# A change to a kernel

A Trainium2 kernel in Tile. Each change is traced through the code before it is run; then its result is given, and at the end why.

## The inputs

From the reference program:

~~~python
D_MODEL = 1024
BATCH = 1
SEQ = 1024
DEPTH = 1
CHUNK = 64
CONV_CH = D_MODEL // 2
CONV_WIDTH = 31
RET_HEADS = 8
RET_DV = (D_MODEL // 2) // RET_HEADS
RET_DK = RET_DV // 2
D_MIX = CONV_CH + RET_HEADS * RET_DV
N_MEM = 256
XATTN_HEADS = 4
XATTN_HEAD_DIM = D_MODEL // XATTN_HEADS
D_FF = 4 * D_MODEL
ROPE_BASE = 10000.0
EPS = 1e-6
IN_SPLITS = (CONV_CH, CONV_CH, RET_HEADS * RET_DK, RET_HEADS * RET_DK, RET_HEADS * RET_DV, RET_HEADS * RET_DV)
D_IN = sum(IN_SPLITS)
GRID_W = 64
CTX_LEN = 256
N_HEADS = 8
N_KV_HEADS = 2
HEAD_DIM = 64
GQA_GROUP = N_HEADS // N_KV_HEADS
ATT_WIDTH = N_HEADS * HEAD_DIM
KV_WIDTH = N_KV_HEADS * HEAD_DIM
CONV_WIDTH_2 = D_MODEL - ATT_WIDTH
CONV_GROUPS = 8
CONV_K = 3
WINDOW = 128
BLOCK = 128
ROPE_THETA = 10000.0
N_EXPERTS = 16
EC_CAPACITY_FACTOR = 2
D_EXPERT = 1024
IN_WIDTH = ATT_WIDTH + 2 * KV_WIDTH + 3 * CONV_WIDTH_2
_drawn_inputs = setup_inputs
def setup_inputs(seed=0):
    out = dict(first_inputs(seed))
    for name, value in second_inputs(seed + 1).items():
        if name != "x":
            out[name + "_2"] = value
    return out
def setup_inputs(seed=0):
    import zlib
    import numpy as np
    out = dict(_drawn_inputs(seed))
    spreads = {}
    factors = {'norm_mix_w': 2.868,
     'conv_b': 3.204,
     'conv_ln_w': 5.297,
     'conv_ln_b': 6.616,
     'ret_gn_w': 6.232,
     'norm_xattn_w': 8.0,
     'norm_mem_w': 8.0,
     'norm_mlp_w': 3.073,
     'ctx_2': 3.867,
     'b_ada_2': 4.615,
     'sink_2': 8.0,
     'g_ffn_2': 3.066}
    for name, (base, spread) in spreads.items():
        noise = np.random.default_rng([zlib.crc32(name.encode()), seed]).standard_normal(out[name].shape)
        drawn = base * np.exp(spread * noise) if base else spread * noise
        out[name] = __import__('jax').numpy.asarray(drawn.astype(out[name].dtype))
    for name, factor in factors.items():
        out[name] = (out[name] * factor).astype(out[name].dtype)
    return out
~~~

## The kernel

This version passes the check below. Parts that the changes do not touch are left out, as marked.

~~~python
import math
from contextlib import ExitStack
import numpy as np
import concourse.bass as bass
import concourse.tile as tile
from concourse import mybir
from concourse._compat import with_exitstack
F32 = mybir.dt.float32
F32R = mybir.dt.float32r
BF = mybir.dt.bfloat16
I32 = mybir.dt.int32
U32 = mybir.dt.uint32
AF = mybir.ActivationFunctionType
OP = mybir.AluOpType
AX = mybir.AxisListType
EPS = 1e-6
MLP_CHUNKS = [2, 2] + [4] * 7
D = 1024
S = 1024
HALF = 512
NEG = -1.0e30
INV_FREQ = [1.0, 0.5623413324356079, 0.3162277638912201, 0.17782793939113617,
            0.10000000149011612, 0.05623413249850273, 0.03162277489900589,
            0.017782794311642647, 0.009999999776482582, 0.005623413249850273,
            0.003162277629598975, 0.0017782794311642647, 0.0010000000474974513,
            0.000562341301701963, 0.0003162277571391314, 0.00017782794020604342]
@with_exitstack
def tile_kernel(ctx: ExitStack, tc: tile.TileContext, d, out, stop=None, dbg=None):
    nc = tc.nc
    pe, act, dve, pool = nc.tensor, nc.scalar, nc.vector, nc.gpsimd
    cst = ctx.enter_context(tc.tile_pool(name="cst", bufs=1))
    ty = ctx.enter_context(tc.tile_pool(name="ty", bufs=1))
    sb = ctx.enter_context(tc.tile_pool(name="sb", bufs=1))
    psum = ExitStack()
    ps = [psum.enter_context(tc.tile_pool(name="psA", bufs=1, space=bass.MemoryType.PSUM))]
    def new_psum(name):
        psum.close()
        ps[0] = psum.enter_context(tc.tile_pool(name=name, bufs=1, space=bass.MemoryType.PSUM))
    ctx.callback(psum.close)
    dr = ctx.enter_context(tc.tile_pool(name="dr", bufs=1, space=bass.MemoryType.DRAM))
    cnt = [0]
    def nm(s):
        cnt[0] += 1
        return f"{s}_{cnt[0]}"
    def R(i, shape, dt=F32, name="r"):
        return sb.tile(shape, dt, tag=f"R{i}", bufs=1, name=nm(name))
    def T(i, shape, dt=F32, name="t"):
        return sb.tile(shape, dt, tag=f"T{i}", bufs=1, name=nm(name))
    def B(i, name="b"):
        return ps[0].tile([128, 512], F32, tag=f"B{i}", bufs=1, name=nm(name))
    class Ring:
        def __init__(self, items):
            self.items, self.n = list(items), 0
        def __call__(self):
            self.n += 1
            return self.items[(self.n - 1) % len(self.items)]
    tn = {}
    ty.tile([128, 72], F32, name="pad")
    def tiny(shape, role=None, ring=32):
        n = tn.get(role, 0)
        tn[role] = n + 1
        return ty.tile(shape, F32, tag=f"y{role or ''}{n % ring}", bufs=1, name=nm("y"))
    cst.tile([128, 16], F32, name="pad")
    ident = cst.tile([128, 128], F32, name="ident")
    with tc.high_priority(offset=3900):
        nc.sync.dma_start(ident, d["ident"])
    small = cst.tile([128, 216], F32, name="small")
    with tc.high_priority(offset=3890):
        nc.sync.dma_start(small, d["small"])
    kc = cst.tile([128, 40], F32, name="kc")
# ... lines 71 to 80 left out
    invf = kc[:, 22:38]
    def bcast(t, src, n):
        nc.sync.dma_start(t, bass.AP(tensor=src.tensor, offset=src.offset, ap=[[0, 128], [1, n]]))
        return t
    def bc(i, src, n=1024):
        return bcast(R(i, [128, n], name="bc"), src, n)
    def split(hi, lo, src):
        act.activation(hi, src, AF.Copy)
        dve.tensor_sub(lo, src, hi.bitcast(F32))
    raw_ring = [Ring([("raw", i) for i in range(3)])]
    w_ring = [Ring(range(5))]
    def raw_unit(src):
        pre, i = raw_ring[0]()
        raw = sb.tile([128, 1024], F32, tag=f"{pre}{i}", bufs=1, name=nm("raw"))
        nc.sync.dma_start(raw, src)
        return raw
    def wunits(src, i0, n, ahead=1500):
        res = []
        with tc.high_priority(offset=ahead):
            for u in range(i0, i0 + n):
                raw = raw_unit(src[u])
                w = sb.tile([128, 2, 1024], F32R, tag=f"W{w_ring[0]()}", bufs=1, name=nm("w"))
                split(w[:, 0, :], w[:, 1, :], raw)
                res.append(w)
        return res
    def mm3(out_, l, r, first, last):
        pe.matmul(out_, l[0], r[0], start=first, stop=False)
        pe.matmul(out_, l[0], r[1], start=False, stop=False)
        pe.matmul(out_, l[1], r[0], start=False, stop=last)
    def tm_part(p, lhs, units, k0, first, last):
        n = 2 * len(units)
        for k in range(n):
            w = units[k // 2]
            o = (k % 2) * 512
            mm3(p, lhs(k0 + k), (w[:, 0, o:o + 512], w[:, 1, o:o + 512]), first and k == 0, last and k == n - 1)
    def tm_block(p, lhs, units):
        tm_part(p, lhs, units, 0, True, True)
    def fm_block(p, unit, rhs, n=512):
        for k in range(8):
            mm3(p[:, :n], (unit[:, 0, k * 128:(k + 1) * 128], unit[:, 1, k * 128:(k + 1) * 128]),
                rhs(k), k == 0, k == 7)
    def rsqrt_of(ss, scale, n=1, eps=EPS):
        v = tiny([128, n])
        dve.tensor_scalar(v, ss, scale, eps, op0=OP.mult, op1=OP.add)
        s = tiny([128, n])
        act.activation(s, v, AF.Sqrt)
# ... lines 127 to 130 left out
        dve.tensor_mul(a, a, v)
        dve.tensor_scalar(a, a, -0.5, 1.5, op0=OP.mult, op1=OP.add)
        r2 = tiny([128, n])
        dve.tensor_mul(r2, r, a)
        return r2
    junk = cst.tile([128, 1024], BF, name="junk")
    def sumsq(x):
        ss = tiny([128, 1])
        act.activation(junk, x, AF.Square, accum_out=ss)
        return ss
    def row_rstd(x):
        return rsqrt_of(sumsq(x), 1.0 / D)
    def unit_rows(x):
        dve.tensor_scalar(x, x, row_rstd(x), None, op0=OP.mult)
        return x
    junk2 = T(6, [128, 1024], BF, name="junk2")
    def unit_tiles(xs):
        n = len(xs)
        ss = tiny([128, n])
        for j, x in enumerate(xs):
            if j % 2 == 0:
                act.activation(junk, x, AF.Square, accum_out=ss[:, j:j + 1])
            else:
                dve.tensor_tensor_reduce(out=junk2, in0=x, in1=x, op0=OP.mult, op1=OP.add, scale=1.0, scalar=0.0,
                                         accum_out=ss[:, j:j + 1])
        r = rsqrt_of(ss, 1.0 / D, n)
        for j, x in enumerate(xs):
            if j % 2 == 0:
                dve.tensor_scalar(x, x, r[:, j:j + 1], None, op0=OP.mult)
            else:
                act.activation(x, x, AF.Copy, scale=r[:, j:j + 1])
        return xs
    def scaled(dst, x, r, gain):
        dve.scalar_tensor_tensor(dst, x, r, gain, op0=OP.mult, op1=OP.mult)
        return dst
    tmod = Ring([4, 5, 7])
    def evac_split(hi, lo, p, gain=None, shift=None):
# ... lines 168 to 170 left out
        elif shift is None:
            act.activation(hi, p, AF.Copy, scale=gain)
            dve.scalar_tensor_tensor(lo, p, gain, hi.bitcast(F32), op0=OP.mult, op1=OP.subtract)
        else:
            n = p.shape[-1]
            f = T(tmod(), [128, n], name="mod")
# ... lines 177 to 179 left out
    def col(c, k):
        return None if c is None else c[:, k:k + 1]
    def to_fm(xs, regs, banks, name="hT", gain=None, shift=None):
        res = []
        for k, reg in enumerate(regs):
            p = B(banks(), "ptT")
            for j, x in enumerate(xs):
                pe.transpose(p[:, j * 128:(j + 1) * 128], x[:, k * 128:(k + 1) * 128], ident)
            h = R(reg, [128, 2, 512], F32R, name=name)
            evac_split(h[:, 0, :], h[:, 1, :], p, col(gain, k), col(shift, k))
            res.append(h)
        return res
    def fm_pairs(xs, regs, banks, gain, shift=None):
        res = []
        for kp in range(4):
            p = B(banks(), "ptP")
            for kk in range(2):
                for j, x in enumerate(xs):
                    o = kk * 256 + j * 128
                    k = 2 * kp + kk
# ... lines 200 to 202 left out
            for kk in range(2):
                k = 2 * kp + kk
                evac_split(h[:, kk, 0, :], h[:, kk, 1, :], p3[:, kk, :], col(gain, k), col(shift, k))
            res.append(h)
        return res
    def pair_rhs(hP, sl):
        def f(k):
            h = hP[k // 2]
            return (h[:, k % 2, 0, sl], h[:, k % 2, 1, sl])
        return f
    def fm_one(x, regs, banks, parts=(0, 1), res=None, gain=None, shift=None):
        res = {} if res is None else res
        for kp in parts:
            p = B(banks(), "pt1")
# ... lines 217 to 220 left out
            if gain is None:
                evac_split(h[:, 0, :], h[:, 1, :], p)
            else:
                f = T(tmod(), [128, 512], name="mod")
                for kk in range(4):
# ... lines 226 to 230 left out
        def f(k):
            h = res[k // 4]
            o = (k % 4) * 128
            return (h[:, 0, o:o + 128], h[:, 1, o:o + 128])
        return f, res
    def tile_of(hT, t):
        half, j = divmod(t, 4)
        def f(k):
            h = hT[half][k]
            return (h[:, 0, j * 128:(j + 1) * 128], h[:, 1, j * 128:(j + 1) * 128])
        return f
    def half_of(hT, half):
        def f(k):
            h = hT[half][k]
            return (h[:, 0, :], h[:, 1, :])
        return f
    def rows(t, n=1):
        return slice(t * 128, (t + n) * 128)
    def dbg_store(name, ap, src):
        if dbg is not None and name in dbg:
            nc.gpsimd.dma_start(dbg[name][ap], src)
    def load(t, src):
        nc.sync.dma_start(t, src)
        return t
    def store(dst, t):
        nc.sync.dma_start(dst, t)
    def dram(shape, name, dt=F32):
        return dr.tile(shape, dt, name=name)
    H = {0: list(range(0, 8)), 1: list(range(8, 16))}
# ... lines 260 to 263 left out
    warm = tiny([128, 1])
    with tc.high_priority(offset=4500):
        dve.memset(warm, 1.0)
        act.activation(warm, warm, AF.Sqrt)
    for half in range(2):
        with tc.high_priority(offset=4000 if half == 0 else 0):
            xs = [load(R([17, 18, 19, 20, 24, 25, 26, 27][half * 4 + j], [128, 1024], name="x"), x_d[rows(half * 4 + j), :])
                  for j in range(4)]
# ... lines 272 to 274 left out
    pos_i = cst.tile([128, 8], I32, name="pos_i")
    load(pos_i, d["positions"])
    posf = cst.tile([128, 8], F32, name="posf")
# ... lines 278 to 282 left out
    TWO_PI = 2 * math.pi
# ... lines 284 to 286 left out
    MAGIC = 12582912.0
    def turns(k, a, unit):
        dve.tensor_scalar(k, a, 1.0 / (TWO_PI * unit), MAGIC, op0=OP.mult, op1=OP.add)
        dve.tensor_scalar(k, k, MAGIC, unit, op0=OP.subtract, op1=OP.mult)
    def less(a, k, c):
        dve.scalar_tensor_tensor(a, k, -c, a, op0=OP.mult, op1=OP.add)
    turns(k1, ang, 1024.0)
    less(ang, k1, C1)
# ... lines 295 to 299 left out
    less(ang, k2, C3)
    dve.tensor_scalar(a2_, ang, math.pi / 2, None, op0=OP.add)
    turns(k2, a2_, 1.0)
    less(a2_, k2, C1)
# ... lines 304 to 313 left out
    for c in range(4):
        ub, ua = wunits(d["w_in_fm"], 2 * c, 2)
        for half in range(2):
            sl = slice(half * HALF, (half + 1) * HALF)
            p = B(pm(), "cb")
            fm_block(p, ub, half_of(hT, half))
            sg = T(tr(), [128, 512], name="sg")
            act.activation(sg, p, AF.Sigmoid)
            p = B(pm(), "ca")
            fm_block(p, ua, half_of(hT, half))
            uh = T(tr2(), [128, 512], name="uh")
            dve.tensor_mul(uh, p, sg)
            store(u_d[c][:, sl], uh)
    with tc.high_priority(offset=-3000):
        for c in range(4):
            uc = load(R(17 + c % 2, [128, 1024], name="u"), u_d[c])
            yc = R(19 + c % 2, [128, 1024], name="y")
            dve.tensor_scalar(yc, uc, convw[:, c, 30:31], convb[:, c:c + 1], op0=OP.mult, op1=OP.add)
            for s in range(1, 31):
                dve.scalar_tensor_tensor(yc[:, s:], uc[:, :1024 - s], convw[:, c, 30 - s:31 - s], yc[:, s:],
                                         op0=OP.mult, op1=OP.add)
            store(y_d[c], yc)
    qr_d = [dram([128, 2, 512], f"qr_{t}") for t in range(8)]
    v_d = [dram([128, 512], f"v_{t}") for t in range(8)]
    yr_d = [dram([128, 512], f"yr_{t}") for t in range(8)]
    uni = wunits(d["w_in_tm"], 4, 4)
    for t in range(8):
        p = B(pm(), "qk")
        tm_block(p, tile_of(hT, t), uni)
        r2 = T(tr(), [128, 512], name="qkr")
        dst = r2.rearrange("p (g h f) -> p g h f", g=16, h=2)
        pv = p.rearrange("p (g h f) -> p (g h) f", g=16, h=2)
        A = T(4 + 2 * (t % 2), [128, 512], name="rotA")
# ... lines 347 to 351 left out
        A = A.rearrange("p (g h f) -> p g h f", g=16, h=2)
# ... lines 353 to 355 left out
        store(qr_d[t][:, 0, :], r2)
    uni = wunits(d["w_in_tm"], 8, 4)
    pv_ring = Ring([0, 1])
    uv = uni
    def v_tile(t):
        p = B(pv_ring(), "v")
        tm_block(p, tile_of(hT, t), uv)
        r2 = T(tr2(), [128, 512], name="vt")
        act.activation(r2, p, AF.Copy)
        store(v_d[t], r2)
    M = load(R(21, [128, 8, 128], name="M"), d["decay"].rearrange("p (h i) -> p h i", h=8))
# ... lines 367 to 370 left out
    def retention(t):
        if t == 0:
            dve.memset(qbd, 0.0)
            qkTs.append(R(6, [128, 2, 512], name="qkT"))
            dve.memset(kvm, 0.0)
        qr = load(R(4 + t % 2, [128, 2, 512], name="qr"), qr_d[t])
# ... lines 377 to 383 left out
        for hh in range(4):
            hs = slice(32 * hh, 32 * hh + 32)
            act.activation(qbd[hs, :, hh, :], p[hs, 0:256].rearrange("p (b i) -> p b i", b=2), AF.Copy)
        PT = []
        for b in range(2):
            p = B(3 + b, "sc")
            pe.matmul(p, qkT[:, (2 + b) * 128:(3 + b) * 128], qbd[:, b].rearrange("p h i -> p (h i)"), start=True, stop=True)
            pf = T(2 + b, [128, 512], name="pf")
            dve.tensor_mul(pf, p, M[:, 4 * b:4 * b + 4, :].rearrange("p h i -> p (h i)"))
            PT.append(pf)
        yF = T(4, [128, 4, 128], name="yF")
        for b in range(2):
            p = B(3 + b, "yin")
            for q in range(2):
                ps_ = slice(q * 256, (q + 1) * 256)
                pe.matmul(p[:, ps_], vt[:, rows(2 * b + q)], PT[b][:, ps_], start=True, stop=True)
            pv = p.rearrange("p (q h i) -> p q h i", q=2, h=2)
            for r in range(2):
# ... lines 402 to 407 left out
        if t > 0:
            px = B(5, "yx")
            for b in range(2):
                ss = slice(b * 256, (b + 1) * 256)
                pe.matmul(px[:, ss], qkT[:, rows(b)], St[:, ss], start=True, stop=True)
            yx = T(6, [128, 8, 64], name="yx")
            dve.tensor_mul(yx, px.rearrange("p (h e) -> p h e", h=8), xi[:, :, None].to_broadcast([128, 8, 64]))
            dve.tensor_add(yt, p3, yx)
        else:
            dve.tensor_copy(yt, p3)
        if t < 7:
# ... lines 419 to 423 left out
            for b in range(2):
                vs = slice(b * 256, (b + 1) * 256)
                pe.matmul(p[:, vs], kzf[:, rows(b)], vt[:, vs], start=True, stop=True)
            p4 = p.rearrange("p (b h e) -> p b h e", b=2, h=4)
            for hh in range(4):
                hs = slice(32 * hh, 32 * hh + 32)
                act.activation(kvm[hs, :, hh, :], p4[hs, :, hh, :], AF.Copy)
            if t == 0:
                dve.tensor_copy(St, kvm.rearrange("p b h e -> p (b h e)"))
            else:
                for b in range(2):
                    vs = slice(b * 256, (b + 1) * 256)
                    dve.scalar_tensor_tensor(St[:, vs], St[:, vs], g128[:, b:b + 1], kvm[:, b].rearrange("p h e -> p (h e)"),
                                             op0=OP.mult, op1=OP.add)
        st = tiny([128, 8, 6], "bst", 1)
        with tc.high_priority(offset=200):
            mv = tiny([128, 8, 2], "bmv", 2)
            for h in range(8):
# ... lines 442 to 450 left out
    for t in range(8):
        v_tile(t)
    ug = wunits(d["w_in_tm"], 0, 4)
    def rg_tile(t):
        p = B(pv_ring(), "rg")
        tm_block(p, tile_of(hT, t), ug)
        r2 = T(tr2(), [128, 512], name="rg")
        act.activation(r2, p, AF.Silu)
        store(qr_d[t][:, 1, :], r2)
# ... lines 460 to 466 left out
    H = {0: [0, 1, 2, 3, 8, 9, 10, 11], 1: [4, 5, 6, 7, 12, 13, 14, 15]}
    ptl = Ring([6, 7])
    zr = Ring([0, 1, 2, 3])
    def merged_ret(half):
        yr = [R(17 + 2 * half + i, [128, 2, 512], name="yr") for i in range(2)]
        for j in range(4):
            load(yr[j // 2][:, j % 2, :], yr_d[half * 4 + j])
        return to_fm([yr[j // 2][:, j % 2, :] for j in range(4)], H[half][:4], ptl, name="mT", gain=g_ret)
    def merged_conv(half):
        hs = slice(half * HALF, (half + 1) * HALF)
        yh = [R(17 + i, [128, 2, 512], name="yh") for i in range(2)]
        for c in range(4):
            load(yh[c // 2][:, c % 2, :], y_d[c][:, hs])
        zs = []
        for j in range(4):
# ... lines 482 to 490 left out
            dve.tensor_scalar(z, p, mv[:, 0:1], r, op0=OP.subtract, op1=OP.mult)
            zs.append(z)
        con = []
        for c in range(4):
# ... lines 495 to 499 left out
            m = R(H[half][4 + c], [128, 2, 512], F32R, name="mT")
            split(m[:, 0, :], m[:, 1, :], f)
            con.append(m)
        return con
    con = [merged_conv(half) for half in range(2)]
# ... lines 505 to 507 left out
    for h in range(4):
        uni = wunits(d["xk_fm"], 2 * h, 2)
        p = B(pmem(), "km")
        for b in range(2):
            fm_block(p[:, b * 256:(b + 1) * 256], uni[b], pair_rhs(memT, slice(0, 256)), n=256)
        kt = R(24 + h, [128, 2, 512], F32R, name="Kt")
        evac_split(kt[:, 0, :], kt[:, 1, :], p)
        Kt.append(kt)
    for nb in range(2):
        uni = wunits(d["xv_tm"], 4 * nb, 4)
        for j in range(2):
            p = B(pmem(), "vm")
            tm_block(p, pair_rhs(memT, rows(j)), uni)
            vt = R(28 + 2 * nb + j, [128, 2, 512], F32R, name="Vt")
            evac_split(vt[:, 0, :], vt[:, 1, :], p)
            Vt[j, nb] = vt
    ret.append(merged_ret(1))
    mT = {half: con[half] + ret[half] for half in range(2)}
    hxT = Ring([4, 5, 6, 7])
    def add_out(src, units_src, act_T, tiles, dst_d, name, hxr):
        for nb in range(2):
            uni = wunits(units_src, 4 * nb, 4)
            cs = slice(nb * 512, (nb + 1) * 512)
            for t in tiles:
                x = load(hxr(), src[rows(t), cs])
                p = B(pm(), "wo")
                tm_block(p, tile_of(act_T, t), uni)
                dve.tensor_add(x, p, x)
                store(dst_d[rows(t), cs], x)
                dbg_store(name, (rows(t), cs), x)
    def hx_place():
        return T(hxT(), [128, 512], name="hx")
    def normed(src, half, g, regs, hregs, name):
        xs = []
        for j in range(4):
            x = load(R(regs[j], [128, 1024], name="hin"), src[rows(half * 4 + j), :])
            xs.append(unit_rows(x))
        return to_fm(xs, hregs, pt, name=name, gain=g)
    h1_d = dram([1024, 1024], "h1_d")
    h2_d = dram([1024, 1024], "h2_d")
    HIN = [17, 18, 19, 20]
# ... lines 549 to 553 left out
    def xattn(half):
        oT = []
        for h in range(4):
            uni = wunits(d["xq_fm"], 2 * h, 2)
            qT = []
            for b in range(2):
                p = B(pm(), "q")
                fm_block(p, uni[b], half_of(hq, half))
                q = R([16, 22][b], [128, 2, 512], F32R, name="qT")
                evac_split(q[:, 0, :], q[:, 1, :], p)
                qT.append(q)
            Ps = []
            for jp in range(2):
                p = B(pt(), "sc")
                for jj in range(2):
                    js = rows(2 * jp + jj)
                    for b in range(2):
                        ks = slice(b * 256, (b + 1) * 256)
                        mm3(p[:, jj * 256:(jj + 1) * 256], (qT[b][:, 0, js], qT[b][:, 1, js]),
                            (Kt[h][:, 0, ks], Kt[h][:, 1, ks]), b == 0, b == 1)
                mx = tiny([128, 2])
# ... lines 575 to 578 left out
                P = T(Pring(), [128, 2, 256], name="P")
# ... lines 580 to 585 left out
                for jj in range(2):
                    dve.tensor_scalar(P[:, jj, :], P[:, jj, :], rs[:, jj:jj + 1], None, op0=OP.mult)
                    Ps.append(P[:, jj, :])
            PT = []
            for m in range(2):
                p = B(pt(), "PT")
                for j in range(4):
                    pe.transpose(p[:, rows(j)], Ps[j][:, rows(m)], ident)
                pr = R([21, 23][m], [128, 2, 512], F32R, name="PT")
                evac_split(pr[:, 0, :], pr[:, 1, :], p)
                PT.append(pr)
            for b in range(2):
                p = B(pm(), "o")
                nb, c0 = divmod(h * 256 + b * 128, 512)
                for m in range(2):
                    vt = Vt[m, nb]
                    mm3(p, (vt[:, 0, c0:c0 + 128], vt[:, 1, c0:c0 + 128]), (PT[m][:, 0, :], PT[m][:, 1, :]),
                        m == 0, m == 1)
                o = R(H[1][2 * h + b], [128, 2, 512], F32R, name="oT")
                evac_split(o[:, 0, :], o[:, 1, :], p)
                oT.append(o)
        return {half: oT}
    oT = xattn(0)
    hq[1] = normed(h1_d, 1, g_x, HIN, H[0], "hq")
    add_out(h1_d, d["xo_tm"], oT, range(4), h2_d, "h2", hx_place)
    oT = xattn(1)
    hm = {}
    hm[0] = normed(h2_d, 0, g_mlp, HIN, H[0], "hm")
    add_out(h1_d, d["xo_tm"], oT, range(4, 8), h2_d, "h2", hx_place)
    hm[1] = normed(h2_d, 1, g_mlp, HIN, H[1], "hm")
    acc = [load(R(24 + t, [128, 1024], name="acc"), h2_d[rows(t), :]) for t in range(8)]
    mod_d = dram([4, 1024], "mod_d")
    mws = T(8, [128, 512], name="mws")
    mjunk = mws[:, 0:256].bitcast(BF)
    mpart = mws[:, 256:384].rearrange("p (h n) -> p h n", h=2)
    crow = {}
    for o in range(2):
        for h in range(2):
            c = bcast(T(4 + 2 * o + h, [128, 512], name="crow"), d["c_rows"][o, h * 512:(h + 1) * 512], 512)
            act.activation(c, c, AF.Silu)
            crow[o, h] = c
    def mod_blocks(b0, n):
        for b in range(b0, b0 + n):
            raw = load(R(32, [128, 1024], name="wada"), d["w_ada"][b])
            for o in range(2 if b < 16 else 1):
                for h in range(2):
                    dve.tensor_tensor_reduce(out=mjunk, in0=raw[:, h * 512:(h + 1) * 512], in1=crow[o, h],
                                             op0=OP.mult, op1=OP.add, scale=1.0, scalar=0.0,
                                             accum_out=mpart[:, h, 48 * o + b:48 * o + b + 1])
    rr = Ring([0, 1])
    rv = Ring([2, 3])
    UT = {0: [16, 21, 22, 23], 1: [17, 18, 19, 20]}
    ch0 = 0
    for ch, fbs in enumerate(MLP_CHUNKS):
        uT = {0: [], 1: []}
        for fb in range(fbs):
            uni = wunits(d["up_fm"], ch0 + fb, 1)
            for half in range(2):
                p = B(pm(), "up")
                fm_block(p, uni[0], half_of(hm, half))
                r = T(rr(), [128, 512], name="relu")
                act.activation(r, p, AF.Relu)
                v = T(rv(), [128, 512], name="sq")
                act.activation(v, r, AF.Square)
                ut = R(UT[half][fb], [128, 2, 512], F32R, name="uT")
                dve.tensor_copy(ut[:, 0, :], v)
                dve.tensor_sub(ut[:, 1, :], v, ut[:, 0, :].bitcast(F32))
                uT[half].append(ut)
        nu = fbs // 2
        if ch < 8:
            order = [(nb, t) for nb in range(2) for t in range(8)]
        else:
            order = [(nb, t) for t in range(8) for nb in range(2)]
        uni = {}
        for nb, t in order:
            if nb not in uni:
                uni[nb] = wunits(d["down_tm"], ch0 + nb * nu, nu)
            sl = slice(nb * 512, (nb + 1) * 512)
            p = B(pm(), "dn")
            tm_block(p, tile_of(uT, t), uni[nb])
            dve.tensor_add(acc[t][:, sl], p, acc[t][:, sl])
        ch0 += fbs
        if 1 <= ch < 7:
            mod_blocks(8 * ch - 8, 8)
    def row_bc(i, r):
        return bc(i, mod_d[r - 2:r - 1, :])
    def gain_of(i, src, r, tmp):
        a = row_bc(i, r)
        g = bc(tmp, src)
        dve.scalar_tensor_tensor(a, a, 1.0, g, op0=OP.add, op1=OP.mult)
        return a
    wf = bc(32, d["norm_f_w"])
    modT = cst.tile([128, 64], F32, name="modT")
    bcol = load(T(5, [128, 64], name="bcol"), d["b_col"])
    dve.tensor_add(modT, mpart[:, 0, :], mpart[:, 1, :])
    dve.tensor_add(modT, modT, bcol)
    a1, ca1, a2c = (cst.tile([128, 8], F32, name=n) for n in ("a1", "ca1", "a2c"))
    for a, o, g in ((a1, 8, g_mix), (ca1, 56, g_mix), (a2c, 32, g_ffn)):
        dve.scalar_tensor_tensor(a, modT[:, o:o + 8], 1.0, g, op0=OP.add, op1=OP.mult)
    sh1, csh, sh2c = modT[:, 0:8], modT[:, 48:56], modT[:, 24:32]
    p = B(pt(), "modT")
    pe.transpose(p[:32, 0:128], modT[:, 16:48], ident)
    mrow = T(6, [32, 128], name="mrow")
    act.activation(mrow, p[:32, 0:128], AF.Copy)
    store(mod_d.rearrange("r (k p) -> (r k) p", k=8), mrow)
    x2_d = dram([1024, 1024], "x2_d")
    hT2 = {}
    Z = [4, 5, 6, 7, 16, 17, 18, 19]
    zs = []
    for t in range(8):
        x = acc[t]
        dbg_store("h3", (rows(t), slice(0, 1024)), x)
        s1 = sumsq(x)
        dve.tensor_mul(x, x, wf)
        s2 = sumsq(x)
        r = rsqrt_of(s1, 1.0 / D)
        q2 = tiny([128, 1])
        dve.tensor_mul(q2, r, r)
        dve.tensor_mul(q2, q2, s2)
        r2 = rsqrt_of(q2, 1.0 / D)
        r3 = tiny([128, 1])
        dve.tensor_mul(r3, r, r2)
        z = R(Z[t], [128, 1024], name="z")
        dve.tensor_scalar(z, x, r3, None, op0=OP.mult)
        act.activation(x, x, AF.Copy, scale=r)
        store(x2_d[rows(t), :], x)
        zs.append(z)
    cx = [unit_rows(load(R(12 + j, [128, 1024], name="ctx"), d["ctx"][rows(j), :])) for j in range(2)]
    hT2[0] = to_fm(zs[:4], H[0], pt, name="hT2", gain=a1, shift=sh1)
    rope = load(T(8, [128, 2, 8, 32], name="rope"), d["rope"].rearrange("p (c t f) -> p c t f", c=2, t=8))
    def rotate(dst, p, nh, t):
        pv = p.rearrange("p (g f) -> p g f", f=32)
        A = T(2, [128, nh * 64], name="rA")
# ... lines 719 to 723 left out
        A = A.rearrange("p (h x f) -> p h x f", h=nh, x=2)
# ... lines 725 to 728 left out
    kvn = [0]
    def kv_tile(lhs, uni, t, kdst, vdst):
        kvn[0] += 1
        p = B(pm(), "kv")
        for k in range(8):
            w = uni[k // 4]
            o = (k % 4) * 256
            mm3(p[:, :256], lhs(k), (w[:, 0, o:o + 256], w[:, 1, o:o + 256]), k == 0, k == 7)
        wk = T(kvn[0] % 2, [128, 512], F32R, name="kd")
        kr = T(6, [128, 128], name="kr")
        if t is not None:
            rotate(kr, p[:, 0:128], 2, t)
        else:
            act.activation(kr, p[:, 0:128], AF.Copy)
        kd = wk.rearrange("p (h l i e) -> p h l i e", h=2, l=2, i=2)
# ... lines 744 to 753 left out
        pv = p[:, 128:256].rearrange("p (h e) -> p h e", h=2)
        with tc.high_priority(offset=100):
            evac_split(v2[:, :, 0, :], v2[:, :, 1, :], pv)
    K2 = [R(24 + i, [128, 1024], F32R, name="K2") for i in range(4)]
    K2c = R(22, [128, 4, 256], F32R, name="K2c")
    V2 = [R(i, [128, 4, 256], F32R, name="V2") for i in (23, 20, 21)]
    q_d = [dram([128, 512], f"q_{t}") for t in range(8)]
    def kv_latent(t, uni):
        kv_tile(tile_of(hT2, t), uni, t, [K2[i][:, rows(t)] for i in range(4)], V2[1 + t // 4][:, t % 4, :])
    def q_tile(t, uni):
        p = B(pm(), "q2")
        tm_block(p, tile_of(hT2, t), uni)
        qr = T(t % 2, [128, 512], name="qr")
        rotate(qr, p, 8, t)
        store(q_d[t], qr)
    ukv = wunits(d["w_in2_kv"], 0, 2)
    for t in range(4):
        kv_latent(t, ukv)
# ... lines 772 to 774 left out
    hT2[1] = to_fm(zs[4:], H[1], pt, name="hT2", gain=a1, shift=sh1)
    uq = wunits(d["w_in2_q"], 0, 4)
    for t in range(8):
        q_tile(t, uq)
    ukv = wunits(d["w_in2_kv"], 0, 2)
    for t in range(4, 8):
        kv_latent(t, ukv)
    sink8 = cst.tile([128, 8], F32, name="sink8")
    bcast(sink8, d["sink"], 8)
    nsink = cst.tile([128, 8], F32, name="nsink")
# ... lines 785 to 791 left out
    PO = Ring([5])
    PTB = Ring([6, 7])
    pT = Ring([(0, 1), (2, 3)])
    w_ring[0] = Ring(range(4))
    PW = sb.tile([128, 3, 640], F32, tag="W4", bufs=1, name="PW")
    def p_place(kv, i):
        if kv == 0:
            return R(28 + i, [128, 640], name="P2")
        return R(18, [128, 640], name="P2") if i == 3 else PW[:, i, :]
    def attention(t):
        qt = load(T(6, [128, 512], name="qt"), q_d[t])
# ... lines 803 to 807 left out
        for r in range(2):
            src = p4[64 * r:64 * r + 64, :, :]
            act.activation(qT[0:64, :, r, :], src, AF.Copy)
            dve.tensor_sub(qT[64:128, :, r, :], src, qT[0:64, :, r, :].bitcast(F32))
        qT = qT.rearrange("p h r i -> p (h r) i")
        lo, hi = max(t - 1, 0), min(t + 1, 7)
        nl = (hi - lo + 1) * 128
        m0 = 0 if t > 0 else 128
        for kv in range(2):
            Pl = []
            for hp in range(2):
# ... lines 819 to 821 left out
                for jj in range(2):
                    h = h0 + jj
                    s2 = ps[0].tile([128, 1024], F32, tag=f"D{jj}", bufs=1, name=nm("s2"))
                    pc, pl, sc = s2[:, 256:512], s2[:, 512:512 + nl], s2[:, 256:512 + nl]
                    pe.matmul(pl, identr, wmr[:, m0:m0 + nl], start=True, stop=False)
                    for l in range(2):
                        pe.matmul(pl, qT[:, h, :], K2[2 * kv + l][:, lo * 128:lo * 128 + nl],
                                  start=False, stop=(l == 1))
                    for l in range(2):
                        pe.matmul(pc, qT[:, h, :], K2c[:, 2 * kv + l, :], start=(l == 0), stop=(l == 1))
                    mx = tiny([128, 1])
                    with tc.high_priority(offset=1000):
                        dve.tensor_reduce(mx, sc, axis=AX.X, op=OP.max)
                        dve.scalar_tensor_tensor(nmx[:, jj:jj + 1], mx, -0.125, nsink[:, h:h + 1], op0=OP.mult, op1=OP.min)
                    P = p_place(kv, 2 * hp + jj)
                    act.activation(P[:, :256 + nl], sc, AF.Exp, bias=nmx[:, jj:jj + 1], scale=0.125,
                                   accum_out=sm[:, 0, jj:jj + 1])
                    Pl.append(P)
                dve.tensor_add(sm[:, 2, :], sink8[:, h0:h0 + 2], nmx)
                act.activation(sm[:, 1, :], sm[:, 2, :], AF.Exp)
# ... lines 842 to 844 left out
                for jj in range(2):
                    P = Pl[2 * hp + jj]
# ... lines 847 to 849 left out
            for kb in range(nkb):
# ... lines 851 to 855 left out
                evac_split(ph, pl_, p)
                vt = kb if kb < 2 else 4 + lo + kb - 2
                vv = V2[vt // 4][:, vt % 4, kv * 128:(kv + 1) * 128]
                last = kb == nkb - 1
                if last:
                    pe.matmul(po[:64, :], vv[:, :64], pl_, start=False, stop=False)
                pe.matmul(po, vv, ph, start=(kb == 0), stop=last)
                if not last:
                    pe.matmul(po[:64, :], vv[:, :64], pl_, start=False, stop=False)
            cor = T(4, [128, 512], name="cor")
            act.activation(cor[64:128, :], po[64:128, :], AF.Copy)
# ... lines 867 to 874 left out
    for c in range(4):
        uni = wunits(d["w_in2_fm"], 3 * c, 3)
        uc = R(16, [128, 1024], name="u2")
        yc = R(17, [128, 1024], name="y2")
        for half in range(2):
            sl = slice(half * HALF, (half + 1) * HALF)
            g = T(8, [128, 512], name="cg")
            p = B(pmc(), "cg")
            fm_block(p, uni[0], half_of(hT2, half))
            with tc.high_priority(offset=2000):
                act.activation(g, p, AF.Copy)
            p = B(pmc(), "hv")
            fm_block(p, uni[1], half_of(hT2, half))
            with tc.high_priority(offset=2000):
                dve.tensor_mul(uc[:, sl], p, g)
        with tc.high_priority(offset=2000):
            dve.tensor_scalar(yc, uc, convw2[:, c, 1:2], None, op0=OP.mult)
            dve.scalar_tensor_tensor(yc[:, 1:], uc[:, :1023], convw2[:, c, 0:1], yc[:, 1:], op0=OP.mult, op1=OP.add)
            dve.scalar_tensor_tensor(yc[:, :1023], uc[:, 1:], convw2[:, c, 2:3], yc[:, :1023], op0=OP.mult, op1=OP.add)
        c_d[c] = dram([128, 1024], f"c_{c}")
        for half in range(2):
            sl = slice(half * HALF, (half + 1) * HALF)
            p = B(pmc(), "bg")
            fm_block(p, uni[2], half_of(hT2, half))
            with tc.high_priority(offset=2000):
                dve.tensor_mul(yc[:, sl], p, yc[:, sl])
            store(c_d[c][:, sl], yc[:, sl])
    w_ring[0] = Ring(range(5))
    new_psum("psC")
    gt1 = row_bc(16, 2)
# ... lines 905 to 915 left out
    lbias = cst.tile([128, 16], F32, name="lbias")
# ... lines 917 to 940 left out
    def mixed(half):
        m2 = []
        for kp in range(4):
            f = R(mfr(), [128, 2, 512], name="mf")
            for i in range(2):
                k = 2 * kp + i
                load(f[:, i, :], at_d[half][rows(k), :] if k < 4 else c_d[k - 4][:, half * 512:(half + 1) * 512])
            for i in range(2):
                m = R(H[half][2 * kp + i], [128, 2, 512], F32R, name="m2")
                split(m[:, 0, :], m[:, 1, :], f[:, i, :])
                m2.append(m)
        m2 = {half: m2}
        hx = [load(R(24 + 4 * half + j, [128, 1024], name="x2"), x2_d[rows(half * 4 + j), :]) for j in range(4)]
        af = aff[:, :, 32 * half:32 * half + 16]
        for nb in range(2):
            uni = wunits(d["w_out2_tm"], 4 * nb, 4)
            for j in range(4):
                t = half * 4 + j
                x = hx[j]
                p = B(pw(), "wo2")
                tm_block(p, tile_of(m2, t), uni)
                sl = slice(nb * 512, (nb + 1) * 512)
                g = T(gtr(), [128, 512], name="gated")
                dve.tensor_mul(g, p, gt1[:, sl])
                dve.tensor_add(x[:, sl], g, x[:, sl])
                if nb == 0:
                    continue
# ... lines 968 to 976 left out
                if t < 7:
                    r = row_rstd(x)
                else:
                    ss = tiny([128, 1])
                    dve.tensor_tensor_reduce(out=junk3, in0=x, in1=x, op0=OP.mult, op1=OP.add, scale=1.0,
                                             scalar=0.0, accum_out=ss)
                    r = rsqrt_of(ss, 1.0 / D)
                store(x3_d[rows(t), :], x)
                dbg_store("x3", (rows(t), slice(0, 1024)), x)
                dve.scalar_tensor_tensor(af[:, j, :], pl[:, :16], r, lbias, op0=OP.mult, op1=OP.add)
                if t >= 6:
                    late.append((t, x, r))
                    continue
                scaled(x, x, r, a2)
# ... lines 991 to 996 left out
        sm = tiny([128, 4])
        dve.tensor_reduce(sm, af, axis=AX.X, op=OP.add)
        dve.reciprocal(sm, sm)
        dve.tensor_mul(af, af, sm[:, :, None].to_broadcast([128, 4, 16]))
# ... lines 1001 to 1007 left out
    G, Iu, If = top[:, 0, :], top[:, 1, :].bitcast(U32), top[:, 2, :]
    Gr = top[:, 3, :]
    dve.memset(top[:, 2:4, :], 0.0)
    src = p[:48, :]
    for r in range(16):
        sl = slice(8 * r, 8 * r + 8)
        dve.max(G[:, sl], src)
        dve.max_index(Iu[:, sl], G[:, sl], src)
        if r < 15:
            dve.match_replace(out=aT, in_to_replace=G[:, sl], in_values=src, imm_value=-1.0)
            src = aT
    for a in late:
        late_rows(*a)
    act.activation(Gr[0:16, :], G[0:16, :], AF.Copy)
    act.activation(Gr[32:48, :], G[32:48, ::-1], AF.Copy)
    dve.tensor_copy(If[0:16, :], Iu[0:16, :])
    dve.tensor_scalar(If[32:48, :], Iu[32:48, ::-1], 512.0, None, op0=OP.add)
    gi = T(0, [128, 6, 16], name="gi")
    p = B(4, "GT")
# ... lines 1027 to 1030 left out
    GT = cst.tile([128, 16], F32, name="GT")
    IT = cst.tile([128, 16], U32, name="IT")
# ... lines 1033 to 1040 left out
    PTB = Ring([6, 7])
# ... lines 1042 to 1045 left out
    def gather(e):
        xs = R(28, [128, 1024], name="xs")
        nc.gpsimd.indirect_dma_start(out=xs, out_offset=None, in_=hf_d,
                                     in_offset=bass.IndirectOffsetOnAxis(ap=IT[:, e:e + 1], axis=0))
        xT[e] = fm_one(xs, [29, 30], PTB)[0]
    gather(0)
    for e in range(16):
# ... lines 1053 to 1055 left out
        for nb in range(2):
            sl = slice(nb * 512, (nb + 1) * 512)
            if e + nb:
                ua = wunits(d["experts"], e * 24 + nb * 8, 4)
            else:
                with tc.issue_after(it_ins.ins):
                    ua = wunits(d["experts"], 0, 4)
# ... lines 1063 to 1080 left out
        for nb in range(2):
# ... lines 1082 to 1087 left out
    sq = tiny([128, 1])
# ... lines 1089 to 1094 left out
    for t4 in (0, 4):
# ... lines 1096 to 1102 left out
    with tc.high_priority(offset=1500):
        ss = tiny([128, 2])
        for nb in range(2):
# ... lines 1106 to 1113 left out
def _tm(W, cols):
    K = W.shape[0]
    res = []
    for c0 in cols:
        b = W[:, c0:c0 + 512].reshape(K // 256, 2, 128, 512)
        res.append(np.transpose(b, (0, 2, 1, 3)).reshape(K // 256, 128, 1024))
    return np.ascontiguousarray(np.concatenate(res, 0))
def _fm(W, cols):
    res = []
    for c0 in cols:
        b = W[:, c0:c0 + 128].reshape(-1, 8, 128, 128)
        res.append(np.transpose(b, (0, 2, 1, 3)).reshape(-1, 128, 1024))
    return np.ascontiguousarray(np.concatenate(res, 0))
def _colp(v):
    return np.ascontiguousarray(v.reshape(-1, 128).T)
def _constants():
# ... lines 1130 to 1144 left out
    same = (j // 64) == (i // 64)
    M = np.zeros((128, 8, 128), np.float64)
# ... lines 1147 to 1149 left out
    col = np.tile(np.arange(64), 16).astype(np.float32)
# ... lines 1151 to 1160 left out
def layout(inputs):
# ... lines 1162 to 1185 left out
    W = f["w_in"]
# ... lines 1187 to 1195 left out
    chunks, r0 = [], 0
    for fbs in MLP_CHUNKS:
# ... lines 1198 to 1201 left out
    W = f["w_in_2"][0]
# ... lines 1203 to 1211 left out
        for nb in (0, 512):
# ... lines 1213 to 1217 left out
def build(shapes, stop=None, dbg=None):
    import concourse.bacc as bacc
    nc = bacc.Bacc("TRN2", target_bir_lowering=False, num_devices=1)
    d = {n: nc.dram_tensor(n, s, dt, kind="ExternalInput").ap() for n, (s, dt) in shapes.items()}
    out = nc.dram_tensor("out_0_dram", (S, D), F32, kind="ExternalOutput").ap()
    dd = {n: nc.dram_tensor(n, s, F32, kind="ExternalOutput").ap() for n, s in (dbg or {}).items()}
    with tile.TileContext(nc) as tc:
        tile_kernel(tc, d, out, stop=stop, dbg=dd)
    return nc
def kernel(**inputs):
    from concourse.bass_utils import run_bass_kernel_spmd as _run
    arrays = layout(inputs)
    nc = build({n: (v.shape, mybir.dt.from_np(v.dtype)) for n, v in arrays.items()})
    r = _run(nc, [arrays], core_ids=[0])
    return r.results[0]["out_0_dram"].reshape(1, S, D)
~~~

## The check

Each version is built for the chip and then run in the instruction-level simulator with its race detector on. The run must end, and the outputs must be finite and agree with the reference within bounds. A version can fail by a data race, a semaphore race, a deadlock, NaN or inf, wrong values, a read of memory that it has not written, or a refusal by the build. The simulator fills memory that was never written with NaN and refuses most reads of bytes that still belong to an earlier tile. Tile gives a tile its slot at its first write; tiles of one tag take their slots in the order in which the code first writes them, while other ready work may be reordered; a deadlock over slots is found when the kernel is built.

## Change 1, to the kernel above

~~~diff
--- before.py
+++ after.py
@@ -15,6 +15,7 @@
 AX = mybir.AxisListType
 EPS = 1e-6
 MLP_CHUNKS = [2, 2] + [4] * 7
+MOD_BLOCKS = [8, 8] + [5] * 6 + [2]
 D = 1024
 S = 1024
 HALF = 512
@@ -635,8 +636,7 @@
     rr = Ring([0, 1])
     rv = Ring([2, 3])
     UT = {0: [16, 21, 22, 23], 1: [17, 18, 19, 20]}
-    ch0 = 0
-    for ch, fbs in enumerate(MLP_CHUNKS):
+    def mlp_chunk(ch, ch0, fbs, last):
         uT = {0: [], 1: []}
         for fb in range(fbs):
             uni = wunits(d["up_fm"], ch0 + fb, 1)
@@ -652,7 +652,7 @@
                 dve.tensor_sub(ut[:, 1, :], v, ut[:, 0, :].bitcast(F32))
                 uT[half].append(ut)
         nu = fbs // 2
-        if ch < 8:
+        if not last:
             order = [(nb, t) for nb in range(2) for t in range(8)]
         else:
             order = [(nb, t) for t in range(8) for nb in range(2)]
@@ -664,9 +664,110 @@
             p = B(pm(), "dn")
             tm_block(p, tile_of(uT, t), uni[nb])
             dve.tensor_add(acc[t][:, sl], p, acc[t][:, sl])
+    pu = Ring([4, 5, 6, 7])
+    def x_place(i, name):
+        if i < 4:
+            return [R(16 + 2 * i + f, [128, 2, 512], F32R, name=name) for f in range(2)]
+        w = sb.tile([128, 2, 2, 512], F32R, tag=f"W{i - 1}", bufs=1, name=nm(name))
+        return [w[:, 0], w[:, 1]]
+    def mlp_chunk_7(ch0):
+        def u_block(unit, half, place):
+            p = B(pu(), "up")
+            fm_block(p, unit, half_of(hm, half))
+            v = T(place, [128, 512], name="sq")
+            act.activation(v, p, AF.Relu)
+            act.activation(v, v, AF.Square)
+            return v
+        def put(op, v):
+            split(op[:, 0, :], op[:, 1, :], v)
+        def w_place():
+            return sb.tile([128, 2, 1024], F32R, tag=f"W{w_ring[0]()}", bufs=1, name=nm("w"))
+        def product(bank, op, w, first, last):
+            for j in range(4):
+                for f in range(2):
+                    o = f * 512
+                    mm3(bank[j], (op[f][:, 0, rows(j)], op[f][:, 1, rows(j)]),
+                        (w[:, 0, o:o + 512], w[:, 1, o:o + 512]), first and f == 0, last and f == 1)
+        def add(bank, half, nb):
+            sl = slice(nb * 512, (nb + 1) * 512)
+            for j in range(4):
+                a = acc[4 * half + j]
+                dve.tensor_add(a[:, sl], bank[j], a[:, sl])
+        xA, xB = x_place(0, "x11"), x_place(1, "s3")
+        s3, x21 = [], []
+        for f in range(2):
+            uni = wunits(d["up_fm"], ch0 + f, 1)
+            a = u_block(uni[0], 0, 2 * f)
+            put(xA[f], a)
+            b = u_block(uni[0], 1, 2 * f + 1)
+            dve.tensor_sub(a, a, b)
+            put(xB[f], a)
+            s3.append(a)
+            x21.append(b)
+        w = wunits(d["down_tm"], ch0, 1)[0]
+        bA = [B(j, "dnA") for j in range(4)]
+        product(bA, xA, w, True, True)
+        add(bA, 0, 0)
+        xC, xD, xE, xF, xG = (x_place(i, n) for i, n in ((2, "x22"), (3, "s1"), (4, "s2"), (5, "x12"), (0, "s4")))
+        for f in range(2):
+            uni = wunits(d["up_fm"], ch0 + 2 + f, 1)
+            b = u_block(uni[0], 1, 6)
+            put(xC[f], b)
+            dve.tensor_add(x21[f], x21[f], b)
+            put(xD[f], x21[f])
+            dve.tensor_sub(s3[f], b, s3[f])
+            put(xE[f], s3[f])
+            a = u_block(uni[0], 0, 7)
+            put(xF[f], a)
+            dve.tensor_sub(a, a, s3[f])
+            put(xG[f], a)
+        def wsplit(src):
+            w = w_place()
+            split(w[:, 0, :], w[:, 1, :], src)
+            return w
+        with tc.high_priority(offset=1500):
+            y11, y12, y22 = (raw_unit(d["down_tm"][ch0 + i]) for i in (0, 2, 3))
+            dve.tensor_sub(y11, y12, y11)
+            t1 = wsplit(y11)
+            dve.tensor_sub(y11, y22, y11)
+            t2 = wsplit(y11)
+            dve.tensor_sub(y12, y22, y12)
+            t3 = wsplit(y12)
+        bB = [B(4 + j, "dnB") for j in range(4)]
+        product(bB, xD, t1, True, True)
+        add(bB, 1, 1)
+        product(bA, xE, t2, False, True)
+        add(bA, 0, 1)
+        with tc.high_priority(offset=1500):
+            y21 = raw_unit(d["down_tm"][ch0 + 1])
+            dve.tensor_sub(y11, y21, y11)
+            t4 = wsplit(y11)
+            w22 = wsplit(y22)
+            w21 = wsplit(y21)
+        product(bA, xB, t3, False, True)
+        add(bA, 1, 1)
+        product(bA, xC, t4, False, True)
+        add(bA, 1, 0)
+        product(bB, xG, w22, False, True)
+        add(bB, 0, 1)
+        bC = [B(j, "dnC") for j in range(4)]
+        product(bC, xF, w21, True, True)
+        add(bC, 0, 0)
+    ch0 = 0
+    mb = 0
+    for ch, fbs in enumerate(MLP_CHUNKS):
+        if ch == 2:
+            w_ring[0] = Ring(range(3))
+        if ch == len(MLP_CHUNKS) - 1:
+            w_ring[0] = Ring(range(5))
+        if 2 <= ch < len(MLP_CHUNKS) - 1:
+            mlp_chunk_7(ch0)
+        else:
+            mlp_chunk(ch, ch0, fbs, ch == len(MLP_CHUNKS) - 1)
         ch0 += fbs
-        if 1 <= ch < 7:
-            mod_blocks(8 * ch - 8, 8)
+        n = MOD_BLOCKS[ch]
+        mod_blocks(mb, n)
+        mb += n
     def row_bc(i, r):
         return bc(i, mod_d[r - 2:r - 1, :])
     def gain_of(i, src, r, tmp):
~~~

### Trace

1. The diff, hunk by hunk.
 - `MOD_BLOCKS = [8, 8] + [5] * 6 + [2]`: nine counts, one per MLP chunk.
 - `mlp_chunk(ch, ch0, fbs, last)`: the old body as a function, on the old tags R16-R23, T0-T3 and W.
 - `pu`: a ring over PSUM banks B4-B7. `x_place`: R16-R23 for i below 4, otherwise tags W3 and W4.
 - `mlp_chunk_7`: a product of two-by-two blocks in seven multiplications. It uses banks 0-3 for bA and bC, 4-7 for bB and the up blocks, T0-T3, T6, T7, the ring W0-W2 and the raw slots.
 - Driver: `w_ring` becomes three slots at ch 2 and five at ch 8. `mod_blocks(mb, n)` runs after every chunk.

2. Do the counts cover w_ada? 8+8+30+2 = 48, as before (six times 8). MLP_CHUNKS has nine entries and MOD_BLOCKS has 2+6+1 = 9. Every block from 0 to 47 is visited once, so each column of `mpart` that was written before is still written.

3. Do T6 and T7 collide with `crow`? `crow[o, h]` sits in T(4+2o+h), so crow[1,0] and crow[1,1] hold T6 and T7. They are read only under `for o in range(2 if b < 16 else 1)`. After ch 0 and ch 1, mb = 16, so their last readers precede ch 2 in the code. The first `u_block(uni[0], 1, 6)` comes in ch 2. T4 and T5 are not touched by the new function. No cycle over T tags.

4. Is the algebra right? Half 0 and half 1 are the row blocks; fb 0,1 and fb 2,3 are the contraction blocks. The old loop took `wunits(d["down_tm"], ch0 + nb * nu, nu)` with nu = 2, so ch0+0 and ch0+1 are Y11 and Y21, while ch0+2 and ch0+3 are Y12 and Y22. The code's names agree.
 - Left operands: S3 = X11-X21, S1 = X21+X22, S2 = X22-S3 = S1-X11, S4 = X12-S2.
 - Right operands: T1 = Y12-Y11, T2 = Y22-T1, T3 = Y22-Y12, and t4 = Y21-T2, the negative of the usual T4.
 - bA is P1 (added to C11), then +S2T2 (added to C12), then +S3T3 (added to C22), then +X22·t4 (added to C21). bB is S1T1 (added to C22), then +S4Y22 (added to C12). bC is X12Y21 (added to C11).
 Each of the four outputs receives its correct sum.

5. Do the PSUM groups survive being read in the middle? bA opens with start=True at f=0 in each bank; later products use start=False. No other matmul touches banks 0-3 until bC, which is a new tile of the same tags. The up blocks stay in 4-7. The Trainium skill's PSUM page says that a matmul without first_mm adds where the bit is set, that last_mm has no observable effect, and that a synchronised read of a partial sum is allowed. The dve.tensor_add between two products reads the bank, and Tile orders the next product behind it. bB takes B4-B7 after the last up block's Relu has read its bank. This closes.

6. X operands over their tags: xA R16-17, xB R18-19, xC R20-21, xD R22-23, xE W3, xF W4, xG R16-17 again. xG is first written in the second `for f` loop, and xA's last reader, `product(bA, xA, w, True, True)`, stands before it and needs nothing from xG. `[128, 2, 2, 512]` is 8 KiB per partition, as is `[128, 2, 1024]`. At ch 2 the tiles left in W3 and W4 belong to finished chunks. No space growth.

7. The three-slot W ring: per chunk eleven tiles pass: up, up, Y11, up, up, t1, t2, t3, t4, w22, w21. t4 takes t1's slot, w22 takes t2's, w21 takes t3's. The reader of t3, `product(bA, xB, t3, False, True)`, stands in the code after w21's write. Is that a cycle? That product needs xB, t3 and bA after `add(bA, 0, 1)`, none of which needs w21. It can be placed while w21's split is not ready, so the slot comes free.

8. The raw slots, by the same method. `raw_ring = [Ring([("raw", i) for i in range(3)])]`, and `raw_unit` makes `sb.tile(..., tag=f"{pre}{i}", bufs=1)`. Let y11 get slot s. Then `y11, y12, y22 = (raw_unit(...) for i in (0, 2, 3))` gives s, s+1 and s+2 modulo 3. No `wunits` call lies between this block and the next raw unit; wsplit takes only W tags, and mod_blocks uses R32. So `y21 = raw_unit(d["down_tm"][ch0 + 1])` gets s+3, which is slot s, y11's own tag.
 At ch 2 the ring might stand at any phase; with three entries the fourth call after y11's lands back on y11's slot in every phase.

9. Is y11 finished by then? Its accessors are the load, `dve.tensor_sub(y11, y12, y11)`, the split into t1, `dve.tensor_sub(y11, y22, y11)`, the split into t2, and then, after y21's tile, `dve.tensor_sub(y11, y21, y11)` and the split into t4. The slot is released only when all of these are done.
 The y21 load is the first write of y21 and needs slot s. Slot s waits for `dve.tensor_sub(y11, y21, y11)`, which reads y21 and so waits for that load. Unlike step 7, the waiting reader depends on the very tile that wants the slot, so no reordering opens it.

10. Could an unseen line have lengthened the ring? `raw_ring` is held in a list, so a replacement is possible, but no printed line shows one. In this phase R0-R15 hold hm, R16-R23 the operands, R24-R31 acc and R32 w_ada. The printed ring has three entries.

11. The remaining places: `split` sources are F32 SBUF tiles, operands and outputs of dve.tensor_sub are SBUF tiles of equal shape, and the Relu reads PSUM on ScalarE. All are legal.

12. Weighing: the algebra, the PSUM accumulation, T6/T7 and the W ring close. The raw ring does not. y21 asks for y11's slot while the instruction that finishes with y11 needs y21, on every schedule, first at chunk 2. The forecast is a deadlock over slots found when the kernel is built; the residual doubt is a ring replaced in a left-out line.

Verdict before the run: it deadlocks (chance of passing: 12 in 100).

### Result

The version deadlocked.

~~~text
DeadlockException: Deadlock detected!
Tile ctx_1770_10943 (needed by I-10944, InstDMACopy from kernel.py::254) is waiting for a slot of tag 'R12' of pool 'sb' (bufs=1); all of that tag's slots are held by hm_1074_6057.
Tile ctx_1777_10960 (needed by I-10961, InstDMACopy from kernel.py::254) is waiting for a slot of tag 'R13' of pool 'sb' (bufs=1); all of that tag's slots are held by hm_1076_6065.
Tile raw_1242_7169 (needed by I-7170, InstDMACopy from kernel.py::96) is waiting for a slot of tag 'raw2' of pool 'sb' (bufs=1); all of that tag's slots are held by raw_1232_7091.
Tile raw_1285_7498 (needed by I-7499, InstDMACopy from kernel.py::96) is waiting for a slot of tag 'raw0' of pool 'sb' (bufs=1); all of that tag's slots are held by raw_1259_7321.
Tile raw_1330_7942 (needed by I-7943, InstDMACopy from kernel.py::96) is waiting for a slot of tag 'raw1' of pool 'sb' (bufs=1); all of that tag's slots are held by raw_1299_7650.
Tile wm_1958_11986 (needed by I-11987, InstDMACopy from kernel.py::254) is waiting for a slot of tag 'T8' of pool 'sb' (bufs=1); all of that tag's slots are held by rope_1808_11057.
If the tiles on a line above must be live at the same time, raise bufs= for their tag or give some of them another tag.
  line 1331, in kernel: nc = build({n: (v.shape, mybir.dt.from_np(v.dtype)) for n, v in arrays.items()})
  line 1325, in build: with tile.TileContext(nc) as tc:
~~~

## Trying a fix

Steps 8 and 9 found this. In the message raw_1242 is y21 of chunk 2, wanting raw2 from raw_1232, which is y11. The lines for raw0 and raw1 follow from it. y12 must occupy the slot that y21 reuses, since its last reader needs no y21.

~~~diff
--- before.py
+++ after.py
@@ -727,5 +727,5 @@
             return w
         with tc.high_priority(offset=1500):
-            y11, y12, y22 = (raw_unit(d["down_tm"][ch0 + i]) for i in (0, 2, 3))
+            y12, y11, y22 = (raw_unit(d["down_tm"][ch0 + i]) for i in (2, 0, 3))
             dve.tensor_sub(y11, y12, y11)
             t1 = wsplit(y11)
~~~

y21 now takes y12's slot, which is released after the split into t3, before and independently of y21. The next chunk takes y11's and y22's slots after t4 and w22, neither of which needs it. Names still match blocks 2, 0 and 3, and no space is added. Remaining risks are a hidden cycle in the three-slot W ring or PSUM, and rounding in the seven-product form; both look small. Chance of passing: 87 in 100.

The patched version stopped with an error in the simulator.

~~~text
RuntimeError: I-7141: start=False matmul into dnA_1208_6903 outside an open accumulation group in that PSUM bank (none started, already stopped, or the data belongs to another group): missing start=True?
~~~

### A second try, on top of the first

The first fault is gone: the build no longer deadlocks, and one that it hid now shows. dnA_1208 is bank 0 of bA in chunk 2. `product(bA, xA, w, True, True)` stops its accumulation group at f == 1. `product(bA, xE, t2, False, True)` then issues start=False into that closed group, which the simulator refuses. The same slip stands in the later bA products with xB and xC, and in `product(bB, xG, w22, False, True)`. Leaving the groups open would make every intermediate `add` read an unfinished group. The repair therefore gives each of the seven products its own complete group and sums in acc: xA·w goes to all four outputs, xE·t2 to three, xB·t3 to two, and xD·t1 to two. The final xC, xG and xF products go to one each.

~~~diff
--- before.py
+++ after.py
@@ -708,5 +708,7 @@
         bA = [B(j, "dnA") for j in range(4)]
         product(bA, xA, w, True, True)
-        add(bA, 0, 0)
+        for half in range(2):
+            for nb in range(2):
+                add(bA, half, nb)
         xC, xD, xE, xF, xG = (x_place(i, n) for i, n in ((2, "x22"), (3, "s1"), (4, "s2"), (5, "x12"), (0, "s4")))
         for f in range(2):
@@ -737,6 +739,9 @@
         product(bB, xD, t1, True, True)
         add(bB, 1, 1)
-        product(bA, xE, t2, False, True)
+        add(bB, 0, 1)
+        product(bA, xE, t2, True, True)
         add(bA, 0, 1)
+        add(bA, 1, 1)
+        add(bA, 1, 0)
         with tc.high_priority(offset=1500):
             y21 = raw_unit(d["down_tm"][ch0 + 1])
@@ -745,9 +750,10 @@
             w22 = wsplit(y22)
             w21 = wsplit(y21)
-        product(bA, xB, t3, False, True)
+        product(bA, xB, t3, True, True)
         add(bA, 1, 1)
-        product(bA, xC, t4, False, True)
         add(bA, 1, 0)
-        product(bB, xG, w22, False, True)
+        product(bA, xC, t4, True, True)
+        add(bA, 1, 0)
+        product(bB, xG, w22, True, True)
         add(bB, 0, 1)
         bC = [B(j, "dnC") for j in range(4)]
~~~

Every product now starts and stops its own group, and every read follows a stop, so the refusal cannot recur. The sums are unchanged: C11 gets two products, C12 four, C21 four and C22 four. No tile is added, and each bank is overwritten only after its adds. There are 14 rounds of adds instead of seven, with slightly different rounding. The accuracy of the differences of blocks is the main remaining doubt. Chance of passing: 88 in 100.

The patched version passed the check.

The pass confirms the order of loads and the sums in `acc`; it was not run on a chip. It cures both faults for the check, but gives up accumulation across products in PSUM, with 14 rounds of adds instead of seven. For the second fault the patch answers a rule of the check alone: by the Trainium skill's PSUM page a stop leaves the written-bits set, so on a chip the refused matmuls would have added to the bank as intended. "y12 must occupy the slot" claims too much: `wsplit(y22)`, `y22`'s last reader, needs no `y21` either. In "neither of which needs it", read as `y21`, `t4` does need it.

## Why change 1 failed

A one-slot tag frees only when every use of its tile is done, so a tile that one of these uses needs may not take that tag. Here `bufs=1` and the three-item ring give `y21` the slot of `y11`, and `dve.tensor_sub(y11, y21, y11)` needs both. Before the change `wunits` split each raw tile of the MLP chunks at once, so no reader of one waited for a later load.

The second fault has its own rule: the simulator, for matmuls issued as these are, refuses start=False after the group's stop. The old code stopped once per block.

On a chip. The build stops while the instructions are being ordered, so no program exists and nothing reaches a chip.

The trace in hindsight. The forecast of a deadlock over slots was right, and steps 8 and 9 decided it. The ring of three that step 10 left open is confirmed. One sentence of step 8 is miscounted: `y21` is the third raw call after `y11`'s, not the fourth, though the s+3 in the same step and the conclusion stand. Step 5 closed the PSUM question by the chip's rules alone, in which stop has no observable effect, and step 12 counted it as closed. The check also keeps account of open groups, and the first try's run was refused there. The build's deadlock had hidden this. The patched version never reads an open group, so no run tested a read in the middle of one. Its pass bears out the block algebra of step 4 and the three-slot W ring of step 7.

To carry over. When a change keeps several tiles of a rotating one-slot ring alive together, count the tiles to the next one on each slot, and check whether any use of the old tile needs the new tile. When it accumulates across products, check the start and stop flags against the checker as well as the chip.
